# Filler matmuls on the tensor engine around the output-norm reductions

A Trainium2 kernel in raw Bass, reviewed for correctness before it was run.

## The reference

~~~python
import math
import jax
import jax.numpy as jnp
from jax import lax
import numpy as np
D_MODEL = 1024
BATCH = 1
SEQ = 256
DEPTH = 2
DEC_BATCH = 8
DEC_SEQ = 8
PAST_LEN = 2048
PAGE_SIZE = 128
N_META = 16
GDN_HEADS = 4
GDN_DK = 128
GDN_DV = 128
GDN_QK_W = GDN_HEADS * GDN_DK
GDN_V_W = GDN_HEADS * GDN_DV
GDN_CONV = 4
GDN_CONV_CH = 2 * GDN_QK_W + GDN_V_W
CHUNK = 64
SC_CH = D_MODEL - GDN_V_W
SC_CONV = 3
D_FF = 2816
NORM_EPS = 1e-6
L2_EPS = 1e-6
OFF_Q = 0
OFF_K = OFF_Q + GDN_QK_W
OFF_V = OFF_K + GDN_QK_W
OFF_Z = OFF_V + GDN_V_W
OFF_BETA = OFF_Z + GDN_V_W
OFF_A = OFF_BETA + GDN_HEADS
OFF_B = OFF_A + GDN_HEADS
OFF_C = OFF_B + SC_CH
OFF_H = OFF_C + SC_CH
PROJ_W = OFF_H + SC_CH
kernel_name = "hymba_gdn_shortconv_macaron_step"
def rms_norm(x, gain):
    xf = x.astype(jnp.float32)
    y = xf * lax.rsqrt(jnp.mean(xf * xf, axis=-1, keepdims=True) + NORM_EPS)
    return (y * gain.astype(jnp.float32)).astype(x.dtype)
def l2_normalize(x):
    return x * lax.rsqrt(jnp.sum(x * x, axis=-1, keepdims=True) + L2_EPS)
def causal_dw_conv(x_ext, w):
    width = w.shape[0]
    t = x_ext.shape[1] - width + 1
    out = x_ext[:, 0:t] * w[0]
    for i in range(1, width):
        out = out + x_ext[:, i:i + t] * w[i]
    return out
def swiglu(x, w_gate, w_up, w_down):
    return (jax.nn.silu(x @ w_gate) * (x @ w_up)) @ w_down
def gdn_chunks(q, k, v, beta, g, s0, chunk):
    bsz, t, h, _ = q.shape
    n = t // chunk
    def blocks(a):
        return jnp.moveaxis(a.reshape((bsz, n, chunk) + a.shape[2:]), 3, 1)
    qb, kb, vb, bb, gb = blocks(q), blocks(k), blocks(v), blocks(beta), blocks(g)
    G = jnp.cumsum(gb, axis=-1)
    idx = jnp.arange(chunk)
    strict = idx[:, None] > idx[None, :]
    incl = idx[:, None] >= idx[None, :]
    diff = G[..., :, None] - G[..., None, :]
    d_strict = jnp.exp(jnp.where(strict, diff, -jnp.inf))
    d_incl = jnp.exp(jnp.where(incl, diff, -jnp.inf))
    kk = jnp.einsum('bhnid,bhnjd->bhnij', kb, kb)
    tmat = bb[..., :, None] * kk * d_strict + jnp.eye(chunk, dtype=jnp.float32)
    u = lax.linalg.triangular_solve(tmat, bb[..., None] * vb, left_side=True, lower=True)
    w = lax.linalg.triangular_solve(tmat, (bb * jnp.exp(G))[..., None] * kb, left_side=True, lower=True)
    qk = jnp.einsum('bhnid,bhnjd->bhnij', qb, kb) * d_incl
    q_dec = qb * jnp.exp(G)[..., None]
    k_tail = kb * jnp.exp(G[..., -1:] - G)[..., None]
    e_last = jnp.exp(G[..., -1])
    xs = tuple(jnp.moveaxis(a, 2, 0) for a in (q_dec, k_tail, u, w, qk, e_last))
    def step(s, inp):
        qd, kt, uc, wc, qkc, el = inp
        nv = uc - jnp.einsum('bhlk,bhkv->bhlv', wc, s)
        o = jnp.einsum('bhlk,bhkv->bhlv', qd, s) + jnp.einsum('bhij,bhjv->bhiv', qkc, nv)
        s = el[..., None, None] * s + jnp.einsum('bhlk,bhlv->bhkv', kt, nv)
        return s, o
    s, o = lax.scan(step, s0, xs)
    o = jnp.transpose(o, (1, 0, 3, 2, 4)).reshape(bsz, t, h, o.shape[-1])
    return o, s
def mixer(h, conv_gdn_buf, sconv_buf, s0, segments, w_in, w_out, conv_gdn, conv_sc, a_log, dt_bias, gdn_norm):
    bsz, t, _ = h.shape
    f32 = jnp.float32
    proj = h @ w_in
    qkv = proj[..., OFF_Q:OFF_Z]
    z = proj[..., OFF_Z:OFF_BETA]
    b_raw = proj[..., OFF_BETA:OFF_A]
    a_raw = proj[..., OFF_A:OFF_B]
    gate_b = proj[..., OFF_B:OFF_C]
    gate_c = proj[..., OFF_C:OFF_H]
    h_in = proj[..., OFF_H:PROJ_W]
    qkv_ext = jnp.concatenate([conv_gdn_buf.astype(qkv.dtype), qkv], axis=1)
    new_conv_gdn = qkv_ext[:, qkv_ext.shape[1] - (GDN_CONV - 1):]
    qkv = jax.nn.silu(causal_dw_conv(qkv_ext, conv_gdn)).astype(f32)
    q = l2_normalize(qkv[..., :GDN_QK_W].reshape(bsz, t, GDN_HEADS, GDN_DK)) * (GDN_DK ** -0.5)
    k = l2_normalize(qkv[..., GDN_QK_W:2 * GDN_QK_W].reshape(bsz, t, GDN_HEADS, GDN_DK))
    v = qkv[..., 2 * GDN_QK_W:].reshape(bsz, t, GDN_HEADS, GDN_DV)
    beta = jax.nn.sigmoid(b_raw.astype(f32))
    g = -jnp.exp(a_log.astype(f32)) * jax.nn.softplus(a_raw.astype(f32) + dt_bias.astype(f32))
    s = s0.astype(f32)
    outs = []
    start = 0
    for length, chunk in segments:
        sl = slice(start, start + length)
        o_seg, s = gdn_chunks(q[:, sl], k[:, sl], v[:, sl], beta[:, sl], g[:, sl], s, chunk)
        outs.append(o_seg)
        start += length
    o = jnp.concatenate(outs, axis=1) if len(outs) > 1 else outs[0]
    o = o * lax.rsqrt(jnp.mean(o * o, axis=-1, keepdims=True) + NORM_EPS) * gdn_norm.astype(f32)
    o = o * jax.nn.silu(z.astype(f32).reshape(bsz, t, GDN_HEADS, GDN_DV))
    o = o.reshape(bsz, t, GDN_V_W).astype(h.dtype)
    u = gate_c * h_in
    u_ext = jnp.concatenate([sconv_buf.astype(u.dtype), u], axis=1)
    new_sconv = u_ext[:, u_ext.shape[1] - (SC_CONV - 1):]
    y_sc = gate_b * causal_dw_conv(u_ext, conv_sc)
    out = jnp.concatenate([o, y_sc], axis=-1) @ w_out
    return out, s, new_conv_gdn, new_sconv
def trunk(x, state_gdn, cache_gdn_conv, cache_sconv, segments, w_in, w_out, conv_gdn, conv_sc,
          a_log, dt_bias, gdn_norm, norm_gains, ffn1_gate, ffn1_up, ffn1_down, ffn2_gate, ffn2_up, ffn2_down):
    states, convs, sconvs = [], [], []
    for l in range(DEPTH):
        ng = norm_gains[l]
        x = x + 0.5 * rms_norm(swiglu(rms_norm(x, ng[0]), ffn1_gate[l], ffn1_up[l], ffn1_down[l]), ng[1])
        mix, s, cg, cs = mixer(rms_norm(x, ng[2]), cache_gdn_conv[l], cache_sconv[l], state_gdn[l], segments,
                               w_in[l], w_out[l], conv_gdn[l], conv_sc[l], a_log[l], dt_bias[l], gdn_norm[l])
        x = x + rms_norm(mix, ng[3])
        x = x + 0.5 * rms_norm(swiglu(rms_norm(x, ng[4]), ffn2_gate[l], ffn2_up[l], ffn2_down[l]), ng[5])
        states.append(s)
        convs.append(cg)
        sconvs.append(cs)
    return x, jnp.stack(states), jnp.stack(convs), jnp.stack(sconvs)
def setup_inputs(seed: int = 0) -> dict:
    key = jax.random.key(seed)
    ks = jax.random.split(key, 20)
    nrm = jax.random.normal
    dt = jnp.exp(jax.random.uniform(ks[9], (DEPTH, GDN_HEADS), minval=math.log(1e-3), maxval=math.log(1e-1)))
    return {
        "x_prompt": nrm(ks[0], (BATCH, SEQ, D_MODEL), jnp.float32),
        "x_sample": nrm(ks[1], (DEC_BATCH, DEC_SEQ, D_MODEL), jnp.float32),
        "state_gdn": 0.1 * nrm(ks[2], (DEPTH, DEC_BATCH, GDN_HEADS, GDN_DK, GDN_DV), jnp.float32),
        "cache_gdn_conv": nrm(ks[3], (DEPTH, DEC_BATCH, GDN_CONV - 1, GDN_CONV_CH), jnp.float32),
        "cache_sconv": nrm(ks[4], (DEPTH, DEC_BATCH, SC_CONV - 1, SC_CH), jnp.float32),
        "meta_tokens": nrm(ks[5], (N_META, D_MODEL), jnp.float32),
        "w_in": nrm(ks[6], (DEPTH, D_MODEL, PROJ_W), jnp.float32) * D_MODEL ** -0.5,
        "w_out": nrm(ks[7], (DEPTH, D_MODEL, D_MODEL), jnp.float32) * D_MODEL ** -0.5,
        "conv_gdn": nrm(ks[8], (DEPTH, GDN_CONV, GDN_CONV_CH), jnp.float32) * GDN_CONV ** -0.5,
        "conv_sc": nrm(ks[10], (DEPTH, SC_CONV, SC_CH), jnp.float32) * SC_CONV ** -0.5,
        "a_log": jnp.log(jax.random.uniform(ks[11], (DEPTH, GDN_HEADS), minval=1.0, maxval=16.0)),
        "dt_bias": dt + jnp.log(-jnp.expm1(-dt)),
        "gdn_norm": 1.0 + 0.01 * nrm(ks[12], (DEPTH, GDN_DV), jnp.float32),
        "norm_gains": 1.0 + 0.01 * nrm(ks[13], (DEPTH, 6, D_MODEL), jnp.float32),
        "ffn1_gate": nrm(ks[14], (DEPTH, D_MODEL, D_FF), jnp.float32) * D_MODEL ** -0.5,
        "ffn1_up": nrm(ks[15], (DEPTH, D_MODEL, D_FF), jnp.float32) * D_MODEL ** -0.5,
        "ffn1_down": nrm(ks[16], (DEPTH, D_FF, D_MODEL), jnp.float32) * D_FF ** -0.5,
        "ffn2_gate": nrm(ks[17], (DEPTH, D_MODEL, D_FF), jnp.float32) * D_MODEL ** -0.5,
        "ffn2_up": nrm(ks[18], (DEPTH, D_MODEL, D_FF), jnp.float32) * D_MODEL ** -0.5,
        "ffn2_down": nrm(ks[19], (DEPTH, D_FF, D_MODEL), jnp.float32) * D_FF ** -0.5,
    }
def reference(x_prompt, x_sample, state_gdn, cache_gdn_conv, cache_sconv, meta_tokens, w_in, w_out,
              conv_gdn, conv_sc, a_log, dt_bias, gdn_norm, norm_gains, ffn1_gate, ffn1_up, ffn1_down,
              ffn2_gate, ffn2_up, ffn2_down):
    weights = (w_in, w_out, conv_gdn, conv_sc, a_log, dt_bias, gdn_norm, norm_gains,
               ffn1_gate, ffn1_up, ffn1_down, ffn2_gate, ffn2_up, ffn2_down)
    bsz, seq, _ = x_prompt.shape
    meta = jnp.broadcast_to(meta_tokens.astype(x_prompt.dtype)[None], (bsz, N_META, D_MODEL))
    xp = jnp.concatenate([meta, x_prompt], axis=1)
    zero_state = jnp.zeros((DEPTH, bsz, GDN_HEADS, GDN_DK, GDN_DV), jnp.float32)
    zero_conv = jnp.zeros((DEPTH, bsz, GDN_CONV - 1, GDN_CONV_CH), x_prompt.dtype)
    zero_sconv = jnp.zeros((DEPTH, bsz, SC_CONV - 1, SC_CH), x_prompt.dtype)
    yp, state_p, conv_p, sconv_p = trunk(xp, zero_state, zero_conv, zero_sconv,
                                         ((N_META, N_META), (seq, CHUNK)), *weights)
    dec_seq = x_sample.shape[1]
    ys, state_s, conv_s, sconv_s = trunk(x_sample, state_gdn, cache_gdn_conv, cache_sconv,
                                         ((dec_seq, dec_seq),), *weights)
    y_prompt = yp[:, N_META:]
    return (y_prompt, ys, state_p.astype(state_gdn.dtype), conv_p, sconv_p,
            state_s.astype(state_gdn.dtype), conv_s, sconv_s)
_drawn_inputs = setup_inputs
def setup_inputs(seed=0):
    import zlib
    import numpy as np
    out = dict(_drawn_inputs(seed))
    spreads = {}
    factors = {}
    for name, (base, spread) in spreads.items():
        noise = np.random.default_rng([zlib.crc32(name.encode()), seed]).standard_normal(out[name].shape)
        drawn = base * np.exp(spread * noise) if base else spread * noise
        out[name] = jnp.asarray(drawn.astype(out[name].dtype))
    for name, factor in factors.items():
        out[name] = (out[name] * factor).astype(out[name].dtype)
    return out
~~~

## The kernel before

This version passed the check below.

Parts that the change does not touch are left out, as marked.

~~~python
from contextlib import ExitStack
import numpy as np
import concourse.bass as bass
from concourse import mybir
F32 = mybir.dt.float32
F32R = mybir.dt.float32r
ALU = mybir.AluOpType
ACT = mybir.ActivationFunctionType
P = 128
DEPTH = 2
D_MODEL = 1024
KT = D_MODEL // P
HEADS = 4
N_PROMPT, N_META = 256, 16
SEQS, SEQ_T = 8, 8
N_SAMPLE = SEQS * SEQ_T
T = N_PROMPT + N_SAMPLE + N_META
TT = 3
TP = TT * P
C_TILE = 2
META_AT = N_SAMPLE
D_FF = 2816
FT = D_FF // P
DH = FT // 2
QKV_T = 12
GW, SW = 4, 3
EPS = 1e-6
G_HIST, S_HIST = GW - 1, SW - 1
G_SEQ0, S_SEQ0 = G_HIST + N_META + N_PROMPT, S_HIST + N_META + N_PROMPT
G_STEP, S_STEP = G_HIST + SEQ_T, S_HIST + SEQ_T
G_LEN, S_LEN = G_SEQ0 + SEQS * G_STEP, S_SEQ0 + SEQS * S_STEP
N_UP, N_DOWN, N_IN, N_OUT = FT, 2 * KT, 14, 4
A_LEN, D_LEN = 2 * KT * P, DH * P
AT_UP = (0, N_UP + N_DOWN + N_IN + N_OUT)
AT_DOWN = (N_UP, N_UP + N_DOWN + N_IN + N_OUT + N_UP)
AT_IN = N_UP + N_DOWN
AT_OUT = AT_IN + N_IN
CHUNKS = 2 * (N_UP + N_DOWN) + N_IN + N_OUT
FIRST_CHUNK = (AT_UP[0], AT_IN, AT_UP[1])
LAST_CHUNK = (AT_IN - 1, AT_UP[1] - 1, CHUNKS - 1)
PR_UP = (0, N_UP + N_DOWN + 2 * N_IN + 2 * N_OUT)
PR_DOWN = (N_UP, PR_UP[1] + N_UP)
PR_IN = N_UP + N_DOWN
PR_OUT = PR_IN + 2 * N_IN
PRODUCTS = 2 * (N_UP + N_DOWN) + 2 * N_IN + 2 * N_OUT
C_GAIN, C_CG, C_CS, C_GN = 0, 48, 96, 108
N_PAR = 109
MASKS = ["ident", "ones", "incl_full", "incl_seq", "same_seq", "pair",
         "lv2", "lv4", "lv8", "lv8_meta", "lv16", "lv32", "lv64", "pick"]
PICK_AT = 2 * HEADS - 1
LEVELS = {0: [2, 4, 8, 16, 32, 64], 1: [2, 4, 8, 16, 32, 64], 2: [2, 4, 8]}
ORDER = [2, 0, 1]
PARTS = 3
PART_KT = [(0, 3), (3, 6), (6, KT)]
LAG = 2
PER_SLOT = 2
NO_PRODUCTS = ("pair", "unit", "o_inv", "o_low", "spread")
READ_AT, OUT_AT = 38, 49
# ... lines 59 to 193 left out
EVACUATED_BY = {
# ... lines 195 to 219 left out
def decoder_trunk(nc, io):
    ctx = ExitStack()
    with ctx:
# ... lines 223 to 239 left out
        X = sb("X", [P, KT, T])
        XH = sb("XH", [P, KT, TP], F32R)
        XL = sb("XL", [P, KT, TP], F32R)
        RAW = [sb(f"RAW{i}", [P, A_LEN]) for i in range(2)]
        WH = [sb(f"WH{i}", [P, A_LEN], F32R) for i in range(2)]
        WL = [sb(f"WL{i}", [P, A_LEN], F32R) for i in range(2)]
# ... lines 246 to 248 left out
        SEQ_S = sb("SEQ_S", [P, SEQS, HEADS, P])
        PR_S = sb("PR_S", [P, HEADS, P])
        PAR_ALL = sb("PAR_ALL", [P, DEPTH, N_PAR])
        HALF_G = sb("HALF_G", [P, DEPTH, 2, KT])
        EPSC = sb("EPSC", [P, 2])
        HIST_G = sb("HIST_G", [P, DEPTH, QKV_T, SEQS, G_HIST])
        HIST_S = sb("HIST_S", [P, DEPTH, 4, SEQS, S_HIST])
        GATE_P = sb("GATE_P", [P, DEPTH, 2, HEADS])
        MK = sb("MK", [P, len(MASKS), P])
        IND = sb("IND", [P, SEQS + 1])
        RB = sb("RB", [P, T])
        SQX = [sb(f"SQX{i}", [P, TP]) for i in range(2)]
        SQY = [sb(f"SQY{i}", [P, T]) for i in range(2)]
        ACCX = sb("ACCX", [P, TP])
        ACCY = sb("ACCY", [P, TP])
        TMP = [sb(f"TMP{i}", [P, T]) for i in range(2)]
        RC = sb("RC", [P, 4, TT])
        NEW_G = sb("NEW_G", [P, QKV_T, 1 + SEQS, G_HIST])
        NEW_S = sb("NEW_S", [P, 4, 1 + SEQS, S_HIST])
        TOK = sb("TOK", [P, 16, TT, HEADS])
        B8 = sb("B8", [P, TT, 2 * HEADS])
        NEG_A = sb("NEG_A", [P, DEPTH, HEADS])
        SEQ_EL = sb("SEQ_EL", [P, HEADS, SEQS + 1])
        SEQ_GB = sb("SEQ_GB", [P, HEADS, SEQS + 1])
        SSQ = sb("SSQ", [P, TT, 2 * HEADS])
# ... lines 274 to 288 left out
        GR, UR, SG, HF = [GR0, GR1], [UR0, UR1], [SG0, SG1], [HF0, HF1]
        (VS, CV0, CV1, RB2), at = stack(g_at, ("VS", [P, TT, HEADS, P], F32), ("CV0", [P, G_LEN], F32),
                                   ("CV1", [P, G_LEN], F32), ("RB2", [P, T], F32))
        CV = [CV0, CV1]
# ... lines 293 to 299 left out
        XB = {0: XM0[:, :, :], 1: XM1[:, :, :], 2: EGB[:, :, :]}
        NVP, KTL = DA, NI
        PS = ctx.enter_context(nc.psum_tensor("PS", [P, 8, 512], F32))
        GROUP_ORDER, LEFT_PSUM, N_EVAC = delta_groups()
        GROUP_INDEX = {name: n for n, name in enumerate(GROUP_ORDER)}
        def sig(name, per, by=1):
            return Signal(ctx.enter_context(nc.semaphore(name)), per, by)
        def sem(name):
            return ctx.enter_context(nc.semaphore(name))
# ... lines 309 to 348 left out
        chain_dve, chain_act = sem("chain_dve"), sem("chain_act")
        def mask(name, width=P):
            return MK[:, MASKS.index(name), 0:width]
        def heads_of(ap):
# ... lines 353 to 355 left out
        def incl(t):
            return mask("incl_seq" if t == C_TILE else "incl_full")
        def bank(i):
            return PS[:, i, :]
        def heads_bank(name):
            return PS[:, 5 + GROUP_INDEX[name] % 3, :].rearrange("p (h n) -> p h n", h=HEADS)
        def blocks(ap, m, parity):
            if len(ap.shape) == 2:
                return ap.rearrange("p (b two m) -> p b two m", two=2, m=m)[:, :, parity, :]
            return ap.rearrange("p h (b two m) -> p h b two m", two=2, m=m)[:, :, :, parity, :]
        GATE_ROWS = PS[0:2 * HEADS, 5 + GROUP_INDEX["gate_rows",] % 3, 0:T]
        SQ_ROWS = PS[0:2 * HEADS, 4, P:P + T]
        P8 = PS[:, 4, 0:24].rearrange("p (t c) -> p t c", t=TT)
        CUM = PS[:, 5 + GROUP_INDEX["cum",] % 3, :]
        GCOL = CUM[:, 24:36].rearrange("p (t h) -> p t h", t=TT)
        GLAST = CUM[:, 36:48].rearrange("p (t h) -> p t h", t=TT)
        SEQ_GL = CUM[:, 48:84].rearrange("p (h s) -> p h s", h=HEADS)
        QK_COLS = PS[:, 4, 24:48].rearrange("p (t c) -> p t c", t=TT)
        O_COLS = PS[:, 4, 48:60].rearrange("p (t h) -> p t h", t=TT)
        Y_COLS, X_COLS = PS[:, 4, 64:67], PS[:, 4, 68:71]
        Y_ROWS, X_ROWS = PS[:, 5, 0:T], PS[:, 6, 0:T]
# ... lines 377 to 392 left out
        STEPS = mixer_steps()
        MASKED = [step[1] for step in STEPS if step[0] == "x" and step[2] == 2]
        SEQ_G = SEQ_GB[:, :, :]
        SEQ_READ = PS[:, 3, :].rearrange("p (h n) -> p h n", h=HEADS)
        NTH = {step: sum(other[0] == step[0] for other in STEPS[:n]) for n, step in enumerate(STEPS)}
        SEQ_NAMES = [name for name in GROUP_ORDER if name[0] == "sn"]
        SEQ_BUF = [EGB, KST]
        PROJ = [("qkv", i) for i in range(QKV_T)] + [("z", i) for i in range(4)] + [("b", i) for i in range(4)]
# ... lines 401 to 405 left out
        def tokens(f):
            return T if f < 2 * DEPTH - 1 else N_PROMPT + N_SAMPLE
        def hidden(buf, c, n):
            return buf[:, bass.ds(c, 1), 0:n].rearrange("p a t -> p (a t)") if not isinstance(c, int) else buf[:, c, 0:n]
# ... lines 410 to 412 left out
        def _(sp):
# ... lines 414 to 433 left out
            def entered(layer, j):
                if (layer, j) != (0, 0):
                    sp.wait_ge(entry_lo.sem, entry_lo.at(j - 1, layer))
            for layer in range(DEPTH):
                if layer > 0:
                    sp.wait_ge(w8_lo.sem, w8_lo.at(0, layer - 1))
# ... lines 440 to 460 left out
        def _(pool):
# ... lines 462 to 483 left out
            pool.wait_ge(in_hist, 32)
            for layer in range(DEPTH):
                pool.wait_ge(y_acc.sem, y_acc.at(KT - 1, layer))
                pool.memset(EXT[:, :, 0:G_HIST], 0.0)
# ... lines 488 to 499 left out
                for step in STEPS:
# ... lines 501 to 514 left out
                    elif what == "pair":
                        pool.wait_ge(evac["dve"].sem, evac["dve"].at(LEFT_PSUM["kk", t][1], layer))
                        if NTH[step] == 0:
                            pool.wait_ge(conv_done.sem, conv_done.at(QKV_T - 1, layer))
                            pool.wait_ge(new_hist.sem, new_hist.at(0, layer))
                        pool.tensor_tensor(MI[:, t, :, :], DA[:, t, :, :], heads_of(mask("pair")),
                                           ALU.mult).then_inc(pair_part.sem, 1)
                    elif what == "x" and step[2] == 2:
# ... lines 523 to 544 left out
                add_squares(layer, 2)
                if layer + 1 < DEPTH:
                    add_squares(layer + 1, 0)
            for m in range(KT):
                pool.wait_ge(x_new.sem, x_new.at(2 * KT + m, DEPTH - 1))
                pool.dma_start(io["y"][:, m, :], X[:, m, 0:N_PROMPT + N_SAMPLE]).then_inc(out_sem, 16)
            pool.wait_ge(out_sem, 16 * KT)
            pool.wait_ge(states_out.sem, states_out.at(1, DEPTH - 1))
            pool.wait_ge(hist_out.sem, hist_out.at(1, DEPTH - 1))
        @block.scalar
        def _(act):
# ... lines 556 to 561 left out
            def split_after(layer, c):
                nxt, at = (layer, c + 2) if c + 2 < CHUNKS else (layer + 1, c + 2 - CHUNKS)
                if nxt < DEPTH:
                    split_high(c % 2, chunk_length(at), raw_value(nxt, at), products.at(end_of_chunk(c), layer))
            def prenorm(layer, j, m):
# ... lines 567 to 586 left out
            def boundary(layer, j):
# ... lines 588 to 590 left out
                nxt = (layer, j + 1) if j < 2 else (layer + 1, 0)
                if nxt[0] < DEPTH:
                    for m in range(KT):
                        prenorm(*nxt, m)
                    x_norm(*nxt)
            def ffn(layer, s):
# ... lines 597 to 612 left out
                def squares(m, b, old):
                    out_tile(layer, j, m, b, n, products.at(PR_DOWN[s] + 2 * m + 1, layer), PS[:, 2 * b, :],
                             y_acc.at(j * KT + m - 2, layer) if old else None)
                for b in range(2):
# ... lines 617 to 619 left out
                with act.Fori(1, KT // 2 - 1) as i:
                    for b in range(2):
                        for k in range(2):
                            split_high(k, D_LEN, raw_in[k].at(AT_DOWN[s] // 2 + 2 * i + b + 1, layer),
                                       products.at(PR_DOWN[s] + 4 * i + 2 * b + k, layer))
                        squares(2 * i + b, b, True)
                for b in range(2):
                    m = KT - 2 + b
                    split_after(layer, AT_DOWN[s] + 2 * m)
                    if b == 0:
                        split_after(layer, AT_DOWN[s] + 2 * m + 1)
                    squares(m, b, True)
            def split_half(layer, c, half):
                cols = slice(half * A_LEN // 2, (half + 1) * A_LEN // 2)
# ... lines 634 to 679 left out
            def mixer(layer):
                for step in STEPS:
# ... lines 682 to 745 left out
                    elif what == "out":
                        m = t
                        out_tile(layer, 1, m, m % 2, T, products.at(PR_OUT + m, layer), PS[:, m % 4, :],
                                 y_acc.at(KT + m - 2, layer) if m >= 2 else None)
                        if m % 2 and m < KT - 1:
# ... lines 751 to 758 left out
            x_norm(0, 0)
            for layer in range(DEPTH):
                ffn(layer, 0)
                act.wait_ge(w8_in.sem, w8_in.at(0, layer))
# ... lines 763 to 772 left out
        def _(dve):
# ... lines 774 to 778 left out
            def split_after(layer, c):
                nxt, at = (layer, c + 2) if c + 2 < CHUNKS else (layer + 1, c + 2 - CHUNKS)
                if nxt < DEPTH:
                    split_low(c % 2, chunk_length(at), split_hi.at(at, nxt))
            def prenorm(layer, j, m):
# ... lines 784 to 800 left out
            def boundary(layer, j):
# ... lines 802 to 812 left out
                for m in range(KT):
# ... lines 814 to 816 left out
                    dve.tensor_tensor(X[:, m, 0:n], X[:, m, 0:n], TMP[m % 2][:, 0:n], ALU.add).then_inc(x_new.sem, 1)
                    if m > 0 and nxt[0] < DEPTH:
                        prenorm(*nxt, m - 1)
                    if m == 2 and nxt[0] < DEPTH:
                        at = FIRST_CHUNK[nxt[1]] + 1
                        dve.wait_ge(split_hi.sem, split_hi.at(at, nxt[0]))
                        dve.tensor_tensor(WL[1][:, 0:A_LEN // 2], RAW[1][:, 0:A_LEN // 2],
                                          WH[1][:, 0:A_LEN // 2].bitcast(F32), ALU.subtract).then_inc(split_lo.sem, 1)
                if nxt[0] < DEPTH:
                    prenorm(*nxt, KT - 1)
                    x_norm(*nxt)
            def ffn(layer, s):
                j, n = 2 * s, tokens(2 * layer + s)
                def up_tile(c, k, split):
                    dve.wait_ge(products.sem, products.at(PR_UP[s] + c, layer))
                    dve.tensor_tensor(GR[k][:, 0:n], PS[:, 2 * k, 0:n], RB[:, 0:n], ALU.mult).then_inc(gate_scaled.sem, 1)
                    dve.tensor_tensor(UR[k][:, 0:n], PS[:, 2 * k + 1, 0:n], RB[:, 0:n], ALU.mult).then_inc(up_scaled.sem, 1)
                    split()
                    dve.wait_ge(silu_done.sem, silu_done.at(s * FT + c, layer))
# ... lines 836 to 852 left out
                with dve.Fori(1, KT // 2 - 1) as i:
                    for b in range(2):
                        for k in range(2):
                            split_low(k, D_LEN, split_hi.at(AT_DOWN[s] + 4 * i + 2 * b + k + 2, layer))
                        out(2 * i + b, b, True)
                for b in range(2):
                    m = KT - 2 + b
                    split_after(layer, AT_DOWN[s] + 2 * m)
                    if b == 0:
                        split_after(layer, AT_DOWN[s] + 2 * m + 1)
                    out(m, b, True)
            def convolve(layer, i):
                kind, n = PROJ[i]
# ... lines 866 to 899 left out
            def projected(layer, i):
                kind, n = PROJ[i]
                ps = PS[:, proj_bank(i), :]
                dve.wait_ge(products.sem, products.at(PR_IN + i, layer))
                if kind == "qkv":
# ... lines 905 to 925 left out
            def mixer(layer):
                for step in STEPS:
# ... lines 928 to 990 left out
                    elif what == "unit":
                        dve.wait_ge(pair_part.sem, pair_part.at(NTH["pair", t], layer))
                        dve.tensor_tensor(MI[:, t, :, :], heads_of(mask("ident")), MI[:, t, :, :],
                                          ALU.subtract).then_inc(pair_set.sem, 1)
                    elif what == "x":
                        _, t, m = step
                        group(step, layer)
                        name = "lv8_meta" if t == C_TILE and m == 8 else f"lv{m}"
                        evacuated(dve.tensor_tensor(XB[t], heads_bank(step), heads_of(mask(name)), ALU.mult))
                    elif what == "y":
                        _, t, m = step
# ... lines 1002 to 1083 left out
            dve.wait_ge(in_par, 16)
            for layer in range(DEPTH):
                for s in range(2):
                    at = C_GAIN + KT * (4 * s + 1)
# ... lines 1088 to 1091 left out
                if m in (2, 4):
                    split_low(m // 2 - 1, A_LEN, split_hi.at(m // 2 - 1))
                prenorm(0, 0, m)
            x_norm(0, 0)
            dve.wait_ge(gate_exp, 1)
            for layer in range(DEPTH):
                ffn(layer, 0)
                dve.wait_ge(w8_hi.sem, w8_hi.at(0, layer))
                dve.tensor_tensor(W8L[:, :], W8R[:, :], W8H[:, :].bitcast(F32), ALU.subtract).then_inc(w8_lo.sem, 1)
                boundary(layer, 0)
                mixer(layer)
                boundary(layer, 1)
                dve.wait_ge(new_hist.sem, new_hist.at(1, layer))
                ffn(layer, 1)
                boundary(layer, 2)
        @block.tensor
        def _(pe):
            def three(out, wh, wl, xh, xl, first, last):
                pe.matmul(out, wh, xh, start=first, stop=False)
                pe.matmul(out, wh, xl, start=False, stop=False)
                return pe.matmul(out, wl, xh, start=False, stop=last)
            def block_of(slot, at):
                return WH[slot][:, at * P:(at + 1) * P], WL[slot][:, at * P:(at + 1) * P]
            def x_tile(kt, n):
                return XH[:, kt, 0:n], XL[:, kt, 0:n]
            def columns(acc, out, ready):
                pe.wait_ge(ready[0], ready[1])
                for t in range(TT):
                    ins = pe.matmul(out[:, t:t + 1], acc[:, tcols(t)], mask("ones", 1), start=True, stop=True)
                return ins
            def rows(col, out):
                for t in range(TT):
                    n = min(P, T - t * P)
                    ins = pe.matmul(out[:, t * P:t * P + n], col[:, t:t + 1].to_broadcast([P, P]), mask("ident", n),
                                    start=True, stop=True)
                return ins
            def entry(layer, j, at, n, first_product):
                early = 5
                def part(slot, kt):
                    for half in range(2):
                        ins = three(PS[:, 2 * slot + half, 0:n], *block_of(slot, half * KT + kt), *x_tile(kt, n),
                                    kt == 0, kt == KT - 1)
                        if kt == KT - 1 and (half == 1 or first_product):
                            ins.then_inc(products.sem, 1)
                def ready(kt):
                    pe.wait_ge(x_lo.sem, x_lo.at(j * KT + kt, layer))
                pe.wait_ge(split_lo.sem, split_lo.at(at, layer))
                for kt in range(3):
                    ready(kt)
                    part(0, kt)
                pe.wait_ge(split_lo.sem, split_lo.at(at + 1, layer))
                if (layer, j) != (0, 0):
                    pe.wait_ge(entry_lo.sem, entry_lo.at(j - 1, layer))
                for kt in range(3):
                    part(1, kt)
                for kt in range(3, early):
                    ready(kt)
                    part(0, kt)
                    part(1, kt)
                for kt in range(early, KT):
                    ready(kt)
                    part(0, kt)
                if (layer, j) == (0, 0):
                    pe.wait_ge(in_masks, 32)
                part(1, early)
                columns(ACCX, X_COLS, (x_acc.sem, x_acc.at(j * KT + KT - 1, layer))).then_inc(x_cols.sem, 1)
                part(1, early + 1)
                pe.wait_ge(x_inv.sem, x_inv.at(j, layer))
                rows(RC[:, 3, :], X_ROWS).then_inc(x_rows.sem, 1)
                for kt in range(early + 2, KT):
                    part(1, kt)
            def ffn(layer, s):
                j, n = 2 * s, tokens(2 * layer + s)
                entry(layer, j, AT_UP[s], n, False)
                def up_chunk(i, k):
                    c = 2 * i + k
                    pe.wait_ge(split_lo.sem, split_lo.at(AT_UP[s] + c, layer))
                    pe.wait_ge(up_scaled.sem, up_scaled.at(s * FT + c - 2, layer))
                    for half in range(2):
                        for kt in range(KT):
                            ins = three(PS[:, 2 * k + half, 0:n], *block_of(k, half * KT + kt), *x_tile(kt, n),
                                        kt == 0, kt == KT - 1)
                    ins.then_inc(products.sem, 1)
                with pe.Fori(1, N_UP // 2) as i:
                    for k in range(2):
                        up_chunk(i, k)
                def down_tile(m, b, first=False, old=True):
                    for half in range(2):
                        pe.wait_ge(split_lo.sem, split_lo.at(AT_DOWN[s] + 2 * m + half, layer))
                        if half == 0 and old:
                            pe.wait_ge(y_copied.sem, y_copied.at(j * KT + m - 2, layer))
                        if half == 0 and not old:
                            pe.wait_ge(gate_scaled.sem, gate_scaled.at(s * FT + FT - 2 + b, layer))
                        for q in range(DH):
                            f = half * DH + q
                            if first:
                                pe.wait_ge(h_lo.sem, h_lo.at(s * FT + f, layer))
                            ins = three(PS[:, 2 * b, 0:n], *block_of(half, q), HH[:, f, 0:n], HL[:, f, 0:n],
                                        f == 0, f == FT - 1)
                        ins.then_inc(products.sem, 1)
                down_tile(0, 0, first=True, old=False)
                down_tile(1, 1, old=False)
                with pe.Fori(1, KT // 2) as i:
                    for b in range(2):
                        down_tile(2 * i + b, b)
            def out_norm(layer, j):
                columns(ACCY, Y_COLS, (y_acc.sem, y_acc.at(j * KT + KT - 1, layer))).then_inc(y_cols.sem, 1)
                pe.wait_ge(y_inv.sem, y_inv.at(j, layer))
                rows(RC[:, 1, :], Y_ROWS).then_inc(y_rows.sem, 1)
            def evacuated(name, layer):
                engine, count = LEFT_PSUM[name]
                pe.wait_ge(evac[engine].sem, evac[engine].at(count, layer))
            def bank_free(name, layer):
                index = GROUP_INDEX[name]
                if index >= 3:
                    evacuated(GROUP_ORDER[index - 3], layer)
            def per_head_products(name, layer, lhsT, rhs, transpose=False):
                bank_free(name, layer)
                out = heads_bank(name)
                for h in range(HEADS):
                    if transpose:
                        ins = pe.transpose(out[:, h, :], lhsT(h), mask("ident"))
                    else:
                        ins = pe.matmul(out[:, h, :], lhsT(h), rhs(h), start=True, stop=True)
                ins.then_inc(filled.sem, 1)
            def o_half(m, first, last):
                for kt in range(HEADS):
                    three(PS[:, m % 4, 0:T], *block_of((m // 2) % 2, (m % 2) * KT + kt), OH[:, kt, 0:T], OL[:, kt, 0:T],
                          first and kt == 0, last and kt == HEADS - 1)
            def mixer(layer):
                for step in STEPS:
                    what, t = step[0], step[-1]
                    if what == "entry":
                        entry(layer, 1, AT_IN, T, True)
                    elif what == "part":
                        _, i, part = step
                        first, end = PART_KT[part]
                        slot = (i // 2) % 2
                        if part == 0:
                            pe.wait_ge(proj_read.sem, proj_read.at(i - 4 if i < 7 else i - 3, layer))
                            pe.wait_ge(split_lo.sem, split_lo.at(AT_IN + i // 2, layer))
                            pe.wait_ge(split_lo2.sem, split_lo2.at(i // 2 - 2, layer))
                        for kt in range(first, end):
                            ins = three(PS[:, proj_bank(i), 0:T], *block_of(slot, (i % 2) * KT + kt), *x_tile(kt, T),
                                        kt == 0, kt == KT - 1)
                        if end == KT:
                            ins.then_inc(products.sem, 1)
                    elif what == "sq_rows":
                        pe.wait_ge(qk_sq.sem, qk_sq.at(t, layer))
                        if t == 0:
                            pe.wait_ge(to_act.sem, to_act.at(0, layer))
                        pick = MK[:, MASKS.index("pick"), PICK_AT - t:PICK_AT - t + 2 * HEADS]
                        pe.matmul(SQ_ROWS, pick, SQX[t % 2][:, 0:T], start=(t == 0),
                                  stop=(t == 2 * HEADS - 1)).then_inc(sq_summed.sem, 1)
                    elif what == "sq_cols":
                        pe.wait_ge(sq_out.sem, sq_out.at(0, layer))
                        for q in range(TT):
                            ins = pe.transpose(QK_COLS[:, q, :], ACCX[0:2 * HEADS, tcols(q)], mask("ident", 2 * HEADS)[0:2 * HEADS])
                        ins.then_inc(qk_cols.sem, 1)
                    elif what == "gate_rows":
                        pe.wait_ge(w8_lo.sem, w8_lo.at(0, layer))
                        for kt in range(KT):
                            cols = slice(2 * HEADS * kt, 2 * HEADS * (kt + 1))
                            ins = three(GATE_ROWS, W8H[:, cols], W8L[:, cols], *x_tile(kt, T), kt == 0, kt == KT - 1)
                        ins.then_inc(filled.sem, 1)
                    elif what == "gate_cols":
                        evacuated(("gate_rows",), layer)
                        for q in range(TT):
                            ins = pe.transpose(P8[:, q, :], ACCX[0:2 * HEADS, tcols(q)], mask("ident", 2 * HEADS)[0:2 * HEADS])
                        ins.then_inc(small.sem, 1)
                    elif what == "cum":
                        pe.wait_ge(gate_g.sem, gate_g.at(0, layer))
                        bank_free(step, layer)
                        pe.matmul(GCOL[:, C_TILE, :], incl(C_TILE), G[:, C_TILE, :], start=True, stop=True)
                        pe.matmul(GLAST[:, C_TILE, :], mask("same_seq"), G[:, C_TILE, :], start=True, stop=True)
                        pe.matmul(GCOL[:, 0:C_TILE, :], incl(0), G[:, 0:C_TILE, :], start=True, stop=True)
                        pe.matmul(GLAST[:, 0:C_TILE, :], mask("ones"), G[:, 0:C_TILE, :], start=True, stop=True)
                        ins = pe.matmul(SEQ_GL, mask("ones"), SEQ_G, start=True, stop=True)
                        ins.then_inc(filled.sem, 1)
                    elif what == "gb":
                        per_head_products(step, layer, lambda h: G[:, t, h:h + 1].to_broadcast([P, P]),
                                          lambda h: incl(t))
                    elif what == "qk":
                        pe.wait_ge(act_out.sem, act_out.at(2 * HEADS - 1, layer))
                        per_head_products(step, layer, lambda h: kT(tcols(t))[:, h, :], lambda h: qT(tcols(t))[:, h, :])
                    elif what == "kk":
                        per_head_products(step, layer, lambda h: kT(tcols(t))[:, h, :], lambda h: kT(tcols(t))[:, h, :])
                    elif what == "vt":
                        pe.wait_ge(act_out.sem, act_out.at(QKV_T - 1, layer))
                        per_head_products(step, layer, lambda h: vT(tcols(t))[:, h, :], None, transpose=True)
                    elif what == "nt":
                        pe.wait_ge(pair_set.sem, pair_set.at(NTH["unit", t], layer))
                        per_head_products(step, layer, lambda h: MI[:, t, h, :], None, transpose=True)
                    elif what == "x":
                        _, t, m = step
                        evacuated(("nt", t) if m == 2 else ("yt", t, m // 2), layer)
                        per_head_products(step, layer, lambda h: DA[:, t, h, :], lambda h: NI[:, t, h, :])
                    elif what == "y":
                        evacuated(("x", *step[1:]), layer)
                        t = step[1]
                        per_head_products(step, layer, lambda h: MI[:, t, h, :], lambda h: XB[t][:, h, :])
                    elif what == "yt":
                        evacuated(("x", *step[1:]), layer)
                        t = step[1]
                        per_head_products(step, layer, lambda h: XB[t][:, h, :], lambda h: MI[:, t, h, :])
                    elif what == "kt":
                        per_head_products(step, layer, lambda h: kT(tcols(t))[:, h, :], None, transpose=True)
                    elif what == "ksT":
                        h = t
                        if h == 0:
                            pe.wait_ge(states_in.sem, states_in.at(0, layer))
                            pe.wait_ge(proj_read.sem, proj_read.at(3, layer))
                        for s in range(SEQS):
                            cols = slice(N_PROMPT + s * SEQ_T, N_PROMPT + (s + 1) * SEQ_T)
                            ins = pe.matmul(SEQ_READ[:, h, s * SEQ_T:(s + 1) * SEQ_T], SEQ_S[:, s, h, :], kT(cols)[:, h, :],
                                            start=True, stop=True)
                        if h == HEADS - 1:
                            ins.then_inc(seq_read.sem, 1)
                    elif what == "oC":
# ... lines 1311 to 1320 left out
                        pe.matmul(SEQ_READ[:, h, 0:N_SAMPLE], NVP[:, t, h, :], QKM[:, t, h, 0:N_SAMPLE],
                                  start=False, stop=True)
                        ins = pe.matmul(SEQ_READ[:, h, N_SAMPLE:], NVP[:, t, h, :], QKM[:, t, h, N_SAMPLE:],
                                        start=True, stop=True)
                        if h == HEADS - 1:
                            ins.then_inc(seq_out.sem, 1)
                    elif what == "kst":
                        pe.wait_ge(seq_keys.sem, seq_keys.at(0, layer))
                        per_head_products(step, layer, lambda h: KST[:, h, :], None, transpose=True)
                    elif what == "ks":
                        evacuated(("st", ORDER[ORDER.index(t) - 1]), layer)
# ... lines 1332 to 1341 left out
                    elif what == "o" and t != C_TILE:
# ... lines 1343 to 1347 left out
                        for h in range(HEADS):
                            pe.matmul(out[:, h, :], NVP[:, t, h, :], QKM[:, t, h, :], start=True, stop=False)
                            ins = pe.matmul(out[:, h, :], PR_S[:, h, :], qT(tcols(t))[:, h, :], start=False, stop=True)
                        ins.then_inc(filled.sem, 1)
                    elif what == "sn":
# ... lines 1353 to 1356 left out
                        pe.matmul(heads_bank(step), KTL[0:N_SAMPLE, C_TILE, h, :], SEQ_BUF[NTH[step] % 2][0:N_SAMPLE, :, :],
                                  start=True, stop=True).then_inc(filled.sem, 1)
                    elif what == "o_cols":
                        if t == C_TILE:
# ... lines 1361 to 1364 left out
                        for h in range(HEADS):
                            ins = pe.matmul(O_COLS[:, t, h:h + 1], vT(tcols(t))[:, h, :], mask("ones", 1),
                                            start=True, stop=True)
                        ins.then_inc(small.sem, 1)
                    elif what == "rob":
                        pe.wait_ge(o_inv.sem, o_inv.at(NTH["o_inv", t], layer))
                        per_head_products(step, layer, lambda h: RO[:, t, h:h + 1].to_broadcast([P, P]),
                                          lambda h: mask("ident"))
                    elif what == "out_o":
                        m = t
# ... lines 1375 to 1380 left out
                        else:
                            pe.wait_ge(seq_copied.sem, seq_copied.at(0, layer))
                        o_half(m, True, False)
                    elif what == "out":
                        m = t
                        if m == 0:
                            pe.wait_ge(mix_lo.sem, mix_lo.at(0, layer))
                        if m >= 4:
                            pe.wait_ge(split_lo.sem, split_lo.at(AT_OUT + m // 2, layer))
                            pe.wait_ge(y_copied.sem, y_copied.at(KT + m - 4, layer))
                            o_half(m, True, False)
                        for kt in range(HEADS, KT):
                            ins = three(PS[:, m % 4, 0:T], *block_of((m // 2) % 2, (m % 2) * KT + kt), *x_tile(kt, T),
                                        False, kt == KT - 1)
                        ins.then_inc(products.sem, 1)
            for layer in range(DEPTH):
                ffn(layer, 0)
                out_norm(layer, 0)
# ... lines 1399 to 1402 left out
def constants():
# ... lines 1404 to 1407 left out
    found = {
        "ident": row == col, "ones": row >= 0, "incl_full": row <= col, "incl_seq": (row <= col) & same,
        "same_seq": same,
        "pair": (row + 1 == col) & (row % 2 == 0),
# ... lines 1412 to 1422 left out
def layout(a):
    L = DEPTH
# ... lines 1425 to 1456 left out
OUTS = {
    "y": [P, KT, N_PROMPT + N_SAMPLE], "new_g": [DEPTH, P, QKV_T, 1 + SEQS, G_HIST],
    "new_s": [DEPTH, P, 4, 1 + SEQS, S_HIST], "state_p": [DEPTH, P, HEADS, P], "state_s": [DEPTH, P, SEQS, HEADS, P],
}
def kernel(**inputs):
# ... lines 1462 to 1465 left out
    for name, a in layout({k: np.asarray(v) for k, v in inputs.items()}).items():
        arrays[f"in_{name}"] = np.ascontiguousarray(a)
        io[name] = nc.dram_tensor(f"in_{name}", a.shape, F32, kind="ExternalInput").ap()
    for name, shape in OUTS.items():
        io[name] = nc.dram_tensor(f"out_{name}", shape, F32, kind="ExternalOutput").ap()
    decoder_trunk(nc, io)
    out = run_bass_kernel_spmd(nc, [arrays], core_ids=[0]).results[0]
    y = out["out_y"].transpose(2, 1, 0).reshape(-1, D_MODEL)
    new_g = out["out_new_g"].transpose(0, 3, 4, 2, 1).reshape(DEPTH, 1 + SEQS, G_HIST, QKV_T * P)
    new_s = out["out_new_s"].transpose(0, 3, 4, 2, 1).reshape(DEPTH, 1 + SEQS, S_HIST, 4 * P)
    state_p = out["out_state_p"].transpose(0, 2, 1, 3)[:, None]
    state_s = out["out_state_s"].transpose(0, 2, 3, 1, 4)
# ... lines 1478 to 1480 left out
~~~

## The change

The tensor engine sits idle at each layer boundary while the output norm is summed, inverted and broadcast, so its clock can drop before the next dense run of products. The change adds `keep_busy(n)`, which issues n identity-by-identity matmuls into a scratch area of PSUM. `out_norm` calls it before the column sums, between those sums and the wait for the inverse, and after the row broadcast, except at the last boundary. The filler results are never read and no semaphore changes.

~~~diff
--- before.py
+++ after.py
@@ -1193,12 +1193,19 @@
                 down_tile(1, 1, old=False)
                 with pe.Fori(1, KT // 2) as i:
                     for b in range(2):
                         down_tile(2 * i + b, b)
+            def keep_busy(n):
+                for _ in range(n):
+                    pe.matmul(PS[:, 4, P:2 * P], mask("ident"), mask("ident"), start=True, stop=True)
             def out_norm(layer, j):
+                keep_busy(4)
                 columns(ACCY, Y_COLS, (y_acc.sem, y_acc.at(j * KT + KT - 1, layer))).then_inc(y_cols.sem, 1)
+                keep_busy(2)
                 pe.wait_ge(y_inv.sem, y_inv.at(j, layer))
                 rows(RC[:, 1, :], Y_ROWS).then_inc(y_rows.sem, 1)
+                if (layer, j) != (DEPTH - 1, 2):
+                    keep_busy(18)
             def evacuated(name, layer):
                 engine, count = LEFT_PSUM[name]
                 pe.wait_ge(evac[engine].sem, evac[engine].at(count, layer))
             def bank_free(name, layer):
~~~

## The check

The check is the build for the chip, then a run in the instruction-level simulator with its race detector on. The run must end, and the outputs must be finite and agree with the reference within bounds. The ways it can end:

A. it passes
B. a data race: two accesses to the same memory (SBUF, PSUM or DRAM) that nothing orders, a PSUM bank conflict among them
C. a semaphore race: a wait that different increments can meet, or an increment or clear that is not ordered with a wait and can change what the wait sees
D. deadlock or hang: instructions wait on each other for ever, whether the build finds the cycle, the simulator stops, or the run times out
E. NaN or inf turns up in an output or on the way
F. wrong values: finite, but they differ from the reference by more than the check allows
G. a read of memory that was never written or still holds another tile's data, or an access out of bounds
H. the build refuses the kernel: no space, an operand or instruction that the hardware rules do not allow, or a check of the builder such as low-precision accumulation
I. the chip stops the program with an error

## The review, before the run

**What the filler touches.** Each filler is `pe.matmul(PS[:, 4, P:2 * P], mask("ident"), mask("ident"), start=True, stop=True)`. It reads MK and writes bank 4, columns 128 to 255, on all 128 partitions. Bank 4 also holds P8 (0:24), QK_COLS (24:48), O_COLS (48:60), Y_COLS (64:67), X_COLS (68:71) and SQ_ROWS (128:464 on partitions 0 to 7). Only SQ_ROWS overlaps in bytes. The bank is shared with all of them.

**Operands.** The identity mask is F32 and 128 by 128, and the output has 128 columns, so it fits one bank. The first `entry` waits on `in_masks` before any filler is issued. Safe.

**Semaphores.** The fillers increment nothing. `y_cols` and `y_rows` stay attached to the last matmul of `columns` and `rows`, so every count is unchanged. No new wait appears, so there is no new cycle.

**Written-bits.** `start=True` clears the bits of bank 4 in all four quadrants. The only multi-matmul group there is SQ_ROWS, which runs from `start=(t == 0)` to `stop=(t == 2 * HEADS - 1)` inside the mixer. No filler falls between, and the next layer's group starts afresh. Safe.

**`keep_busy(4)`.** This runs before the `y_acc` wait, so earlier readers of bank 4 must already be done.
- X_COLS: `entry` made the tensor engine wait on `x_inv`.
- O_COLS: `rob` waits on `o_inv`.
- SQ_ROWS: `sq_cols` waits on `sq_out`.
- Previous Y_COLS: the previous `out_norm` waited on `y_inv`.

This batch looks closed.

**`keep_busy(18)`.** This follows the `y_inv` wait, so the reader of Y_COLS has finished. DVE then works from Y_ROWS in bank 5. The next bank 4 access is X_COLS, written by the same engine in program order. Closed.

**`keep_busy(2)`, the place that deserves the least trust.** The order is `columns(ACCY, Y_COLS, ...).then_inc(y_cols.sem, 1)`, then two fillers, then `pe.wait_ge(y_inv.sem, ...)`. The `y_cols` increment lets another engine read `PS[:, 4, 64:67]` to form the root and inverse. At that moment the tensor engine goes straight on to write `PS[:, 4, 128:256]`.

The reader waits only for `columns`, not for the fillers. The fillers do not wait for the reader, since `y_inv` is awaited after them. Nothing orders the pair in either direction. It occurs at every boundary: three per layer, six in all.

The bytes are disjoint, 64:67 against 128:256, but the bank and all four quadrants are the same. The Trainium skill's page "PSUM — Partial Sum Buffer" says a tensor-engine write and a vector or scalar read in one bank and quadrant collide even at different columns, so guards must go by bank. The two fillers are fp32 128-column matmuls issued back to back, so overlap in time is likely as well.

The earlier version appears to respect this rule. In `sq_rows`, `if t == 0: pe.wait_ge(to_act.sem, ...)` holds back SQ_ROWS although its bytes do not touch P8 in the same bank. The rotating groups in banks 5 to 7 also wait on `bank_free`. In the visible parts, no pair of engines is left unordered on one bank. A checker that works by bank would therefore accept the old version and reject this one.

**Remaining doubt.** If the detector compares only byte ranges, nothing here overlaps unsafely. The filler results are never read, so the values would be unchanged and the version would pass. The consumer of Y_COLS is in an omitted part. However, `y_cols` followed by `y_inv` leaves it little choice but to read bank 4 inside that window.

**Numerics and uninitialised reads.** The fillers write finite zeros and ones to a scratch area. SQ_ROWS is overwritten by its own `start` matmul before it is read. Safe.

Chances: A 0.31, B 0.62, C 0.01, D 0.01, E 0.01, F 0.01, G 0.01, H 0.01, I 0.01.

Forecast: B.

## The result

The version failed with a data race.

~~~text
PsumBankConflict: PSUM bank conflict (core 0): Activation READ(PS) and the earlier PE WRITE(PS) both use PSUM bank 4, partitions 0-31, and nothing orders them: the earlier instruction is PE instruction #1599 and engine Activation is only synchronized with PE instructions through #1597. Two engines may not access one 2048-byte PSUM bank within the same 32-partition quadrant at the same time, reads included and whether or not their bytes overlap (here partitions 0-127 on PE and 0-127 on Activation): the bank is one single-ported RAM per partition and the hardware does not arbitrate. On trn2 the NEFF runs to completion and NRT reports TRAINIUM_NC_ERROR_TYPE_PSUM_COLLISION (NRT_EXEC_COMPLETED_WITH_ERR, code 1004), a colliding read can return corrupted data and a colliding Activation or DVE write is mostly dropped; measured for every pairing of a PE write, an Activation read or write and a DVE read or write in one block, clean across quadrants and across banks. Order the two with a semaphore wait, or put them on different banks. (neuron-cc's scheduler fences such pairs, in a pass concourse does not run; Tile serializes the accesses to each PSUM bank.)
Prior Instruction I-5186 :  PE Matmult out=[dt.float32@PS_set+2176:[[4096, 128], [1, 128]]] in=[dt.float32@MK_69_set:[[1792, 128], [1, 128]], dt.float32@MK_69_set:[[1792, 128], [1, 128]]] start_tensor_calc=True stop_tensor_calc=True tile_size=(128, 128) tile_position=(0, 0) 
Current Instruction I-1189 : ACT Activation wait:S[y_cols]>=1 out=[dt.float32@RC_80_set:[[12, 128], [1, 3]]] in=[dt.float32@PS_set+2112:[[4096, 128], [1, 3]], dt.float32@EPSC_65_set:[[2, 128], [1, 1]], 0.0009765625, 0] func=ActivationFunctionType.Sqrt  update:S[y_root]++1
~~~

## The repair

A later version passed the same check. Against the failing version:

~~~diff
--- before.py
+++ after.py
@@ -1190,21 +1190,22 @@
                                         f == 0, f == FT - 1)
                         ins.then_inc(products.sem, 1)
                 down_tile(0, 0, first=True, old=False)
                 down_tile(1, 1, old=False)
                 with pe.Fori(1, KT // 2) as i:
                     for b in range(2):
                         down_tile(2 * i + b, b)
             def keep_busy(n):
                 for _ in range(n):
-                    pe.matmul(PS[:, 4, P:2 * P], mask("ident"), mask("ident"), start=True, stop=True)
+                    pe.matmul(PS[:, 7, 0:P], mask("ident"), mask("ident"), start=True, stop=True)
             def out_norm(layer, j):
-                keep_busy(4)
+                if j != 1:
+                    keep_busy(4)
                 columns(ACCY, Y_COLS, (y_acc.sem, y_acc.at(j * KT + KT - 1, layer))).then_inc(y_cols.sem, 1)
                 keep_busy(2)
                 pe.wait_ge(y_inv.sem, y_inv.at(j, layer))
                 rows(RC[:, 1, :], Y_ROWS).then_inc(y_rows.sem, 1)
                 if (layer, j) != (DEPTH - 1, 2):
                     keep_busy(18)
             def evacuated(name, layer):
                 engine, count = LEFT_PSUM[name]
                 pe.wait_ge(evac[engine].sem, evac[engine].at(count, layer))
~~~

## Why

**The fault.** `keep_busy(n)` writes `PS[:, 4, P:2 * P]`. Bank 4 also holds `Y_COLS`, `PS[:, 4, 64:67]`. In `out_norm` the order on the tensor engine is:

1. `columns(ACCY, Y_COLS, ...).then_inc(y_cols.sem, 1)` writes the three column sums, and its last matmul raises `y_cols`.
2. `keep_busy(2)` issues two more matmuls into bank 4.
3. Only then comes `pe.wait_ge(y_inv.sem, y_inv.at(j, layer))`.

The increment in step 1 releases the ScalarE instruction that reads `Y_COLS`. Its semaphore proves that `columns` has finished and says nothing about the two matmuls behind it. Those matmuls do not wait for the reader either, because the wait that covers the reader stands after them. The pair is unordered in both directions.

**The message agrees.** Element offset 2176 is 4 × 512 + 128, the filler's output. Offset 2112 is 4 × 512 + 64, which is `Y_COLS`. The reader is a `Sqrt` that carries `wait:S[y_cols]>=1` and writes three columns of `RC`. One increment per `out_norm` makes a wait for 1 fit the first call, layer 0 and j = 0.

ScalarE is synchronized with the tensor engine through #1597, and the conflicting write is #1599. That fits `columns` ending at #1597 and the two fillers being #1598 and #1599. The bytes are disjoint, yet both accesses cover all 128 partitions of one bank, and the rule goes by bank and quadrant.

**What the repair does.** The line that removes the fault is `pe.matmul(PS[:, 7, 0:P], mask("ident"), mask("ident"), start=True, stop=True)`. While ScalarE reads bank 4, the fillers now write bank 7. `Y_ROWS` is in bank 5 and `X_ROWS` in bank 6, and the FFN products shown use banks 0 to 3. This is a cure: the two engines no longer share a bank in that window, whatever the timing.

**The guard.** `if j != 1:` around `keep_busy(4)` does not touch the reported pair, which came from the later `keep_busy(2)` and, by the count, at j = 0. It belongs to the move. Bank 7 is one of the rotating mixer banks, `5 + GROUP_INDEX[name] % 3`. At j = 1 those four fillers would follow the mixer directly and run before the `y_acc` wait, with no wait of their own; only the waits inside the mixer stand between them and the evacuation of the last group in bank 7. At j = 0 and j = 2 an FFN lies between.

**Not settled.** The bank move without the guard was not run, so the guard's necessity is not shown. The check stopped at the first conflict, in the first `out_norm` by the count, so `keep_busy(18)` and the `keep_busy(4)` of later calls were not judged by that run. In the code shown, `keep_busy(4)` comes after waits that cover the readers of `X_COLS`, `O_COLS`, `SQ_ROWS` and the previous `Y_COLS`, and `keep_busy(18)` comes after the `y_inv` wait. The readers of `P8` and `QK_COLS` are in omitted lines. Keeping bank 4 and dropping only `keep_busy(2)` might therefore also have passed (not run).

## On a chip

Yes, it can do harm. The Trainium skill's page "PSUM — Partial Sum Buffer" reports, as measured on trn2, that a TensorE write and a ScalarE read overlapping in one bank and quadrant end the run with status 1004 and can give the reader wrong data, even at disjoint columns; here that data would be the sums behind the output norm. Whether two short fillers really overlap the read in time on a given run is not shown.

## The review in hindsight

The forecast was right. The deciding step was to ask, for each batch separately, which semaphore covers the neighbouring reader: "The reader waits only for `columns`, not for the fillers. The fillers do not wait for the reader, since `y_inv` is awaited after them." It then judged the pair by bank and quadrant, where the disjoint bytes 64:67 and 128:256 would have closed the matter wrongly. It also took the `to_act` wait before `SQ_ROWS` as a sign that the earlier version kept to the bank rule. The tool's message bears out that the check goes by bank; what `to_act` signals is in omitted lines.

Two flaws: the list under `keep_busy(4)` left out the readers of `P8` and `QK_COLS`, and "overlap in time is likely as well" was asserted without any timing for the reader's wake-up against two fillers. The verdict did not need the timing, since the tool's report rests on missing order.

## What to carry to other kernels

When dummy or filler matmuls are added, treat their PSUM output as a real write: list every access by another engine to that bank and the quadrants it covers, not only to the same columns, and every accumulation group still open there, since a `start=True` matmul clears the written-bits of that bank in those quadrants. A semaphore attached to an earlier matmul does not cover matmuls issued after it, so work placed between "signal the reader" and "wait for the reader's result" must stay off the reader's bank and quadrants. When the scratch area moves to another bank, repeat the check for that bank's own users at each call site.
